# A change to a kernel

A Trainium2 kernel in raw Bass. Each change is traced through the code before it is run; then its result is given, and at the end why.

## The inputs

From the reference program:

~~~python
D_MODEL = 1024
BATCH = 1
SEQ = 256
DEPTH = 1
N_META = 16
RMS_EPS = 1e-6
N_HEADS = 16
HEAD_DIM = 64
ATTN_WIDTH = N_HEADS * HEAD_DIM
ROT_DIM = HEAD_DIM // 4
ROPE_THETA = 500000.0
IDX_HEADS = 8
IDX_DIM = 64
IDX_ROT_DIM = IDX_DIM // 4
TOPK_KEYS_MAX = 256
Q_BLOCK = 128
SSM_INNER = 2 * D_MODEL
SSM_HEAD_DIM = 64
SSM_HEADS = SSM_INNER // SSM_HEAD_DIM
SSM_GROUPS = 4
SSM_STATE = 128
CONV_WIDTH = 4
CONV_CH = SSM_INNER + 2 * SSM_GROUPS * SSM_STATE
CHUNK = 128
N_EXPERTS = 32
TOP_K = 4
EXPERT_FF = D_MODEL
SWIGLU_LIMIT = 7.0
SWIGLU_ALPHA = 1.702
N_BRANCH = 2
IN_SPLITS = (ATTN_WIDTH, ATTN_WIDTH, ATTN_WIDTH, IDX_HEADS * IDX_DIM, IDX_DIM, IDX_HEADS, SSM_INNER, SSM_INNER, SSM_GROUPS * SSM_STATE, SSM_GROUPS * SSM_STATE, SSM_HEADS, N_BRANCH * D_MODEL)
IN_WIDTH = sum(IN_SPLITS)
kernel_name = "hybrid_dsa_ssd_moe_block"
_drawn_inputs = setup_inputs
def setup_inputs(seed: int = 0) -> dict:
    key = jax.random.key(seed)
    ks = jax.random.split(key, 21)
    def nrm(k, shape, scale):
        return jax.random.normal(k, shape, jnp.float32) * scale
    dt0 = jnp.exp(jax.random.uniform(ks[6], (DEPTH, SSM_HEADS), jnp.float32) * (math.log(0.1) - math.log(0.001)) + math.log(0.001))
    return {
        'x': nrm(ks[0], (BATCH, SEQ, D_MODEL), 1.0),
        'meta_tokens': nrm(ks[1], (N_META, D_MODEL), 1.0),
        'norm1_g': 1.0 + nrm(ks[2], (DEPTH, D_MODEL), 0.05),
        'w_in': nrm(ks[3], (DEPTH, D_MODEL, IN_WIDTH), D_MODEL ** -0.5),
        'conv_w': nrm(ks[4], (DEPTH, CONV_WIDTH, CONV_CH), CONV_WIDTH ** -0.5),
        'conv_b': nrm(ks[5], (DEPTH, CONV_CH), 0.02),
        'dt_bias': dt0 + jnp.log(-jnp.expm1(-dt0)),
        'a_log': jnp.log(jax.random.uniform(ks[7], (DEPTH, SSM_HEADS), jnp.float32, 1.0, 16.0)),
        'd_skip': 1.0 + nrm(ks[8], (DEPTH, SSM_HEADS), 0.1),
        'ssm_norm_g': 1.0 + nrm(ks[9], (DEPTH, SSM_INNER), 0.05),
        'w_o_attn': nrm(ks[10], (DEPTH, ATTN_WIDTH, D_MODEL), ATTN_WIDTH ** -0.5),
        'w_o_ssm': nrm(ks[11], (DEPTH, SSM_INNER, D_MODEL), SSM_INNER ** -0.5),
        'w_out': nrm(ks[12], (DEPTH, D_MODEL, D_MODEL), D_MODEL ** -0.5),
        'norm2_g': 1.0 + nrm(ks[13], (DEPTH, D_MODEL), 0.05),
        'w_router': nrm(ks[14], (DEPTH, D_MODEL, N_EXPERTS), D_MODEL ** -0.5),
        'b_router': nrm(ks[15], (DEPTH, N_EXPERTS), 0.01),
        'w_gate_up': nrm(ks[16], (DEPTH, N_EXPERTS, D_MODEL, 2 * EXPERT_FF), D_MODEL ** -0.5),
        'b_gate_up': nrm(ks[17], (DEPTH, N_EXPERTS, 2 * EXPERT_FF), 0.02),
        'w_down': nrm(ks[18], (DEPTH, N_EXPERTS, EXPERT_FF, D_MODEL), EXPERT_FF ** -0.5),
        'b_down': nrm(ks[19], (DEPTH, N_EXPERTS, D_MODEL), 0.02),
        'final_g': 1.0 + nrm(ks[20], (D_MODEL,), 0.05),
    }
def setup_inputs(seed=0):
    import zlib
    import numpy as np
    out = dict(_drawn_inputs(seed))
    spreads = {}
    factors = {'b_gate_up': 5.693, 'b_down': 6.619}
    for name, (base, spread) in spreads.items():
        noise = np.random.default_rng([zlib.crc32(name.encode()), seed]).standard_normal(out[name].shape)
        drawn = base * np.exp(spread * noise) if base else spread * noise
        out[name] = jnp.asarray(drawn.astype(out[name].dtype))
    for name, factor in factors.items():
        out[name] = (out[name] * factor).astype(out[name].dtype)
    return out
~~~

## The kernel

This version passes the check below. Parts that the changes do not touch are left out, as marked.

~~~python
import math
import numpy as np
import concourse.bass as bass
from concourse import mybir
F32 = mybir.dt.float32
BF16 = mybir.dt.bfloat16
I32 = mybir.dt.int32
U32 = mybir.dt.uint32
ALU = mybir.AluOpType
ACT = mybir.ActivationFunctionType
AX = mybir.AxisListType
P = 128
D = 1024
SEQ = 256
N_META = 16
T_ALL = N_META + SEQ
RT = SEQ // P
KD = D // P
HEADS, HD = 16, 64
# ... lines 20 to 24 left out
SSM_INNER = 2 * D
SSM_HEADS = 32
GROUPS = 4
GH = SSM_HEADS // GROUPS
CONV_W = 4
CONV_TILES = (SSM_INNER + 2 * GROUPS * P) // P
EXPERTS = 32
TOP_K = 4
FF = D
# ... lines 34 to 36 left out
SLOTS = 64
OVERFLOW_MAX = SEQ * TOP_K // SLOTS
# ... lines 39 to 45 left out
C_Q, C_K, C_V, C_QI = 0, 1024, 2048, 3072
# ... lines 47 to 52 left out
RING = 5
FIRST_TILES = ((0, 1), (1, 2), (2, 3), (3, 4), (4, 6), (6, 8))
RAW = 2
SLOT = KD * 512
# ... lines 57 to 59 left out
def constants():
# ... lines 61 to 70 left out
    parts = {
# ... lines 72 to 77 left out
        "experts": np.tile(np.arange(EXPERTS), (P, 1)),
        "row_expert": part % EXPERTS,
        "rope": rope.reshape(P, -1),
        "codes": np.tile((EXPERTS * block + np.arange(EXPERTS)[None, :]).reshape(1, -1), (P, 1)),
        "thresholds": np.tile((SLOTS * block + 0 * np.arange(EXPERTS)[None, :]).reshape(1, -1), (P, 1)),
        "turns": np.tile(np.arange(OVERFLOW_MAX), (P, 1)),
    }
    at, where = 0, {}
# ... lines 86 to 88 left out
    return np.concatenate([a.astype(np.float32) for a in parts.values()], axis=1), where
def build(nc, x, x_t, cols_in, heads_in, w_small, w_blocks, w_router, b_router, w_gate_up, b_gate_up, w_down, b_down, final_g, out):
    table, where = constants()
    const_dram = nc.inline_tensor(table, name="const_table")
    sums_dram = nc.dram_tensor("decay_sums", (GROUPS, GH * SEQ), F32, kind="Internal")
    def mem(name, cols, dt=F32):
        return nc.alloc_sbuf_tensor(name, [P, cols], dt)
# ... lines 96 to 98 left out
    ident, tri_le, tri_lt, ones = cst("ident"), cst("tri_le"), cst("tri_lt"), mem("ones", P)[:, :]
    slots = cst("slots").rearrange("p (b s) -> p b s", b=4)
    rope_tab = cst("rope").rearrange("p (t c) -> p t c", t=3)
# ... lines 102 to 109 stand in the diff
    hnT = mem("hnT", KD * T_ALL)[:, :].rearrange("p (k t) -> p k t", k=KD)
    ssmT = mem("ssmT", 16 * SEQ)[:, :].rearrange("p (k t) -> p k t", k=16)
    arena = mem("arena", 16800)
    bias_parts = mem("bias_parts", 2 * FF, BF16)
    conv_col = [[cols1[:, w * CONV_TILES + j:w * CONV_TILES + j + 1] for j in range(CONV_TILES)] for w in range(CONV_W)]
    convb_col = [cols1[:, 96 + j:97 + j] for j in range(CONV_TILES)]
# ... lines 116 to 121 stand in the diff
            at[0] += n
            assert at[0] <= region.shape[1], (at[0], region.shape)
            return region[:, at[0] - n:at[0]]
        return carve
    def split(ap, a):
        return ap.rearrange("p (a b) -> p a b", a=a)
# ... lines 128 to 133 left out
    rstd_row, unscaled = start_rest[:, 4 * T_ALL:5 * T_ALL], split(start_rest[:, 5 * T_ALL:7 * T_ALL], RAW)
    bias_raw = early[0:EXPERTS, 0:2 * FF]
# ... lines 136 to 166 stand in the diff
    gates = split(arena[:, 0:RT * 2 * D], RT)
# ... lines 168 to 186 left out
    carve = carver(arena)
# ... lines 188 to 233 left out
    PS = nc.alloc_psum_tensor("ps", [P, 8, 512], F32)
    def bank(i):
        return PS[:, i, :]
    def wslot(name):
        n = NB[name] % RING
        return split(weights[:, n * SLOT:n * SLOT + (S_COLS if name == "S" else SLOT)], KD)
# ... lines 240 to 246 left out
    def sem(name):
        return nc.alloc_semaphore(name)
# ... lines 249 to 251 left out
    sums_in = [sem(f"sums_in{i}") for i in range(2)]
# ... lines 253 to 256 left out
    zeroed = sem("zeroed")
# ... lines 258 to 270 stand in the diff
    turn_ps, turn_ok = sem("turn_ps"), sem("turn_ok")
# ... lines 272 to 295 left out
    def loaded(eng, name):
        n = NB[name]
        eng.wait_ge(slot_in[n % RING], 16 * (n // RING + 1))
# ... lines 299 to 303 left out
    def real(t):
        return slice(N_META + P * t, N_META + P * t + P)
    block = nc.Block()
    with block:
        @block.sync
        def _(sp):
# ... lines 310 to 312 left out
            def load_held(keys):
                for e, kind, i in keys:
                    if kind == "gu":
                        at = FF * 2 * (i % 4)
                        sp.dma_start(held[e, kind, i][0], w_gate_up[e, i // 4, :, at:at + 2 * FF]).then_inc(held_in[e, kind, i], 16)
# ... lines 318 to 320 left out
            def load_down(e, i, cols=slice(0, 2 * SLOT), landed=None):
                dst = weights[:, 4 * SLOT + cols.start:4 * SLOT + cols.stop]
                sp.dma_start(dst, w_down[bass.ds(e, 1), i, :, cols].rearrange("e p n -> (e p) n")).then_inc(landed or dn_in[i], 16)
            def load_gate_up(e, i, cols=slice(0, 2 * SLOT), landed=None):
                dst = weights[:, 2 * SLOT * i + cols.start:2 * SLOT * i + cols.stop]
                sp.dma_start(dst, w_gate_up[bass.ds(e, 1), i, :, cols].rearrange("e p n -> (e p) n")).then_inc(landed or gu_in[i], 16)
# ... lines 327 to 340 stand in the diff
                    sp.dma_start(w_r, w_router[0].rearrange("(k p) n -> p k n", p=P)).then_inc(late_in, 16)
                    sp.dma_start(br_bc, b_router[0].partition_broadcast(P)).then_inc(late_in, 16)
                    sp.dma_start(bdn[0:EXPERTS, :], b_down[0]).then_inc(late_in, 16)
                    sp.dma_start(gf_bc, final_g.partition_broadcast(P)).then_inc(late_in, 16)
# ... lines 345 to 348 left out
                if name == "X4":
# ... lines 350 to 356 stand in the diff
                    sp.dma_start(const[:, :], const_dram[:, :]).then_inc(const_in, 16)
                    sp.dma_start(weights[:, 0:S_COLS], w_small).then_inc(slot_in[0], 16)
                    sp.dma_start(bc.rearrange("p i h -> p (i h)"), heads_in).then_inc(vec_in, 16)
                elif name == "X0":
                    sp.dma_start(weights[:, SLOT + SLOT // 2:2 * SLOT], w_blocks[0, :, SLOT // 2:]).then_inc(slot_in[1], 16)
                else:
                    at = n % RING * SLOT
                    sp.dma_start(weights[:, at:at + SLOT], w_blocks[n - 1]).then_inc(slot_in[n % RING], 16)
            def load_expert(u, e, peeled=False):
# ... lines 366 to 369 left out
                for kind, parts, load, freed, counts in (("gu", GU_PARTS, load_gate_up, gu_free, KD), ("dn", DN_PARTS, load_down, dn_free, 4)):
                    per = KD // parts
                    for i in range(parts):
# ... lines 373 to 378 left out
                        width = 2 * SLOT // per
# ... lines 380 to 423 left out
            sp.wait_ge(out_in, 16 * RT)
# ... lines 425 to 431 stand in the diff
                pool.wait_ge(bias_part, 2 * i + 1)
                pool.tensor_copy(bias_parts[EXPERTS * i:EXPERTS * i + EXPERTS, :], bias_part16)
# ... lines 434 to 459 stand in the diff
                return pe.transpose(dst, src, ident[0:src.shape[0], 0:src.shape[0]])
            def small_proj():
                loaded(pe, "S")
                for t in range(3):
                    rows = real(t) if t < 2 else slice(0, N_META)
# ... lines 465 to 469 left out
            for j in range(CONV_TILES):
# ... lines 471 to 484 left out
                if j == 0:
                    pe.wait_ge(sums_ok, 4)
                    pe.matmul(bank(0)[:, 0:T_ALL], ones, squares[0][:, 0:T_ALL], start=True, stop=True).then_inc(sums_ps, 1)
                if j == RAW:
                    small_proj()
                if j == 9:
# ... lines 491 to 574 stand in the diff
                    mm = pe.matmul(bank(2 + n % 4), hnT[:, k, real(t)], wslot(name)[:, k, :], start=(k == 0), stop=(k == KD - 1))
# ... lines 576 to 587 left out
            def at(i):
# ... lines 589 to 596 left out
            def turn_keys(ks):
                for k in ks:
                    turned([(slice(0, N_META), kraw[0:N_META, 2, P * k:P * k + P]), (real(0), kraw[:, 0, P * k:P * k + P]),
                            (real(1), kraw[:, 1, P * k:P * k + P])])
# ... lines 601 to 613 stand in the diff
            index_scores(0, range(4), 0, 6)
# ... lines 615 to 924 left out
        def _(act_e):
            chain = [0]
            def link(ins):
                chain[0] += 1
                ins.then_inc(act_chain, 1)
                act_e.wait_ge(act_chain, chain[0])
            def act_f(o, i, f, **kw):
                return nc.scalar.activation(o, i, f, **kw)
            def copy(o, i):
                return nc.scalar.activation(o, i, ACT.Copy)
# ... lines 935 to 940 left out
            act_f(rstd_row, bank(0)[:, 0:T_ALL], ACT.Sqrt, scale=1.0 / D, bias=stat[:, 8:9]).then_inc(root1, 1)
            act_e.wait_ge(small_ps, 1)
            copy(small[:, 0:2, :].rearrange("p t c -> p (t c)"), bank(0)[:, 0:208])
            copy(small[0:N_META, 2, :], bank(0)[0:N_META, 208:312]).then_inc(small_ok, 1)
            act_e.wait_ge(dt_dve, 1)
# ... lines 946 to 948 left out
            act_f(dt_l, dt_e, ACT.Ln, bias=ones[:, 0:1]).then_inc(dt_act, 1)
# ... lines 950 to 995 stand in the diff
            def half(v, c, t):
                return v[:, t, 512 * c:512 * c + 512]
            def turned(m, b, d, cols):
                act_e.wait_ge(turn_ps, m + 1)
                copy(d, bank(b)[:, cols]).then_inc(turn_ok, 1)
            def relu(n, banks, width):
# ... lines 1002 to 1004 left out
                act_f(split(relu_b[:, n % 2, 0:2 * width], 2), PS[:, banks:banks + 2, 0:width], ACT.Relu, scale=HD ** -0.5).then_inc(relu_ok, 1)
            def keys_turned(ks):
                for k in ks:
# ... lines 1008 to 1016 stand in the diff
            copy(qiT[:, 0, :], bank(6)[:, SEQ:2 * SEQ]).then_inc(turn_ok, 1)
# ... lines 1018 to 1144 left out
        def _(dve):
            V = nc.vector
            chain = [0]
            def link(ins):
                chain[0] += 1
                ins.then_inc(dve_chain, 1)
                dve.wait_ge(dve_chain, chain[0])
# ... lines 1152 to 1171 left out
            def conv(j):
                dve.wait_ge(conv_ps, j + 1)
                if j >= 3:
                    dve.wait_ge(xbc_ok, j - 2)
# ... lines 1176 to 1180 left out
                for back in range(1, CONV_W):
                    i = V.scalar_tensor_tensor(out=ca[:, back:], in0=ps[:, 0:T_ALL - back], scalar=conv_col[3 - back][j],
                                               in1=ca[:, back:], op0=ALU.mult, op1=ALU.add)
# ... lines 1184 to 1189 stand in the diff
                    dve.wait_ge(vec_in, 16)
                    link(V.tensor_tensor(dt_x, small[:, :, 72:104], bc[:, 0, :].unsqueeze(1).broadcast_to([P, 3, 32]), ALU.add))
                    V.scalar_tensor_tensor(out=dt_n, in0=dt_x, scalar=-1.0, in1=dt_x, op0=ALU.mult, op1=ALU.min).then_inc(dt_dve, 1)
                conv(j)
                if j == RAW + 1:
                    dve.wait_ge(dt_act, 1)
                    V.scalar_tensor_tensor(out=dtv, in0=dt_x, scalar=0.0, in1=dt_l, op0=ALU.max, op1=ALU.add).then_inc(dt_dve, 1)
                    dve.wait_ge(dt_dve, 2)
                    V.scalar_tensor_tensor(out=adt, in0=dtv, scalar=-1.0, in1=ea_log.unsqueeze(1).broadcast_to([P, 3, 32]),
# ... lines 1199 to 1275 stand in the diff
                v4 = v.rearrange("p t (h e) -> p t h e", h=n_heads)
# ... lines 1277 to 1284 left out
                V.tensor_tensor(b, tmp[2], tmp[3], ALU.add).then_inc(rope_ok, 1)
# ... lines 1286 to 1294 left out
            def add_index_heads(n, t, heads_of):
                keys = P * (t + 1)
                dve.wait_ge(relu_ok, n + 1)
                for i in heads_of:
                    for o in range(2):
                        w = small[:, t, 64 + 2 * i + o:65 + 2 * i + o]
                        first = 512 * o + keys * (i - heads_of[0])
# ... lines 1302 to 1516 left out
def laid_out(inputs):
    w_in = np.asarray(inputs["w_in"])[0].reshape(KD, P, -1)
    o_ssm, o_attn, w_out = (np.asarray(inputs[n])[0] for n in ("w_o_ssm", "w_o_attn", "w_out"))
    def block(name):
# ... lines 1521 to 1526 left out
        at = C_QI if name == "QI" else base + 512 * i
        return w_in[:, :, at:at + 512]
    def rows(a):
        return a.transpose(1, 0, 2).reshape(P, -1)
    gate_up = np.asarray(inputs["w_gate_up"])[0].reshape(EXPERTS, GU_PARTS, KD // GU_PARTS, P, 2 * FF)
# ... lines 1532 to 1545 stand in the diff
        "w_down": down.transpose(0, 1, 3, 2, 4).reshape(EXPERTS, DN_PARTS, P, 2 * SLOT),
    }
def kernel(**inputs):
# ... lines 1549 to 1554 left out
    for name in _INS:
        a = _np.ascontiguousarray(laid[name])
        arrays[f"in_{name}_dram"] = a
        args.append(nc.dram_tensor(f"in_{name}_dram", a.shape, _mybir.dt.from_np(a.dtype), kind="ExternalInput").ap())
    args.append(nc.dram_tensor("out_dram", (1, SEQ, D), _mybir.dt.float32, kind="ExternalOutput").ap())
# ... lines 1560 to 1562 left out
~~~

## The check

Each version is built for the chip and then run in the instruction-level simulator with its race detector on. The run must end, and the outputs must be finite and agree with the reference within bounds. A version can fail by a data race, a semaphore race, a deadlock, NaN or inf, wrong values, a read of memory that it has not written, or a refusal by the build. The simulator fills memory that was never written with NaN and refuses most reads of bytes that still belong to an earlier tile.

## Change 1, to the kernel above

~~~diff
--- before.py
+++ after.py
@@ -102,8 +102,8 @@
     weights = mem("weights", (RING + 1) * SLOT)
     last_slot = weights[:, RING * SLOT:]
     hrow = mem("hrow", RT * D)[:, :].rearrange("p (t d) -> p t d", t=RT)
-    cols = mem("cols", P + 24)
-    cols1, cols2 = cols[:, 0:P], cols[:, P:P + 24]
+    cols = mem("cols", P + 40)
+    cols1, cols2 = cols[:, 0:P], cols[:, P:P + 40]
     small_t = mem("small", 3 * 104)
     small = small_t[:, :].rearrange("p (t c) -> p t c", t=3)
     stat = mem("stat", 64)
@@ -116,6 +116,7 @@
     g1_col = [cols1[:, 120 + k:121 + k] for k in range(KD)]
     ssmg_cols = cols2[:, 0:16]
     g2_cols = cols2[:, 16:24]
+    skip_col = [cols2[:, 24 + j:25 + j] for j in range(16)]
     def carver(region, start=0):
         at = [start]
         def carve(n):
@@ -136,31 +137,29 @@
     bias_part16 = early[0:EXPERTS, 2 * FF:3 * FF].bitcast(BF16)
     carve = carver(arena)
     xbcT = split(carve(CONV_TILES * T_ALL), CONV_TILES)
-    conv_acc = split(carve(3 * T_ALL), 3)
-    bc = split(carve(3 * 32), 3)
-    dt_x, dt_n, dt_e, dt_l, dtv, adt, wdec = (split(carve(96), 3) for _ in range(7))
-    ea_log = carve(32)
-    acs = split(carve(6 * 32), 6)
-    eacs = split(carve(2 * 32), 2)
-    cdec = carve(32)
+    yT = split(carve(4 * SEQ), 4)
     xr = split(carve(2 * 512), 2)
     xdt = split(carve(2 * 512), 2)
-    xsk = split(carve(2 * 512), 2)
-    br = split(carve(2 * P), 2)
-    cbm = split(carve(2 * P), 2)
-    ss_y = carve(16)
-    argm = split(carve(2 * 512), 2)
-    yrow = split(carve(2 * 512), 2)
+    decay1 = split(carve(GH * P), GH)
+    cb = carve(3 * P + SEQ)
     sums_bc = [carve(GH * SEQ), hrow.rearrange("p t d -> p (t d)")]
+    sums_meta = [split(carve(2 * SEQ), 2) for _ in range(2)]
+    conv_acc_flat = carve(3 * T_ALL)
+    conv_acc = split(conv_acc_flat, 3)
+    decay_meta = split(conv_acc_flat[:, 0:2 * SEQ], 2)
+    xm, xdt_meta = conv_acc_flat[:, 512:640], conv_acc_flat[:, 640:768]
+    bc = split(carve(2 * 32), 2)
+    dt_x, dt_n, dt_e, dt_l, dtv, adt = (split(carve(96), 3) for _ in range(6))
+    ea_log = carve(32)
+    acs = split(carve(4 * 32), 4)
+    neg_acs = split(carve(2 * 32), 2)
     acs_rows = carve(SEQ)
-    carve_last = carver(last_slot)
-    xm = carve_last(512)
-    xdec = carve_last(512)
-    xmdec = carve_last(512)
-    prev = split(carve_last(2 * 512), 2)
-    gated = carve_last(512)
-    tanh_z = carve_last(512)
-    square_junk = carve_last(512)
+    rstd_y = acs_rows
+    to_end = carve(32)
+    dt_meta, to_end_meta = carve(8), carve(8)
+    decay0 = split(last_slot[:, 0:GH * SEQ], GH)
+    y_square = last_slot[:, 2048:3072]
+    gated = last_slot[:, 3072:4096]
     carve = carver(arena)
     kraw = split(carve(3 * D), 3)
     qiraw = split(carve(RT * 512), RT)
@@ -258,13 +257,12 @@
     dt_dve, dt_act, acs_ps = sem("dt_dve"), sem("dt_act"), sem("acs_ps")
     conv_ps, conv_ok, xbc_ok = sem("conv_ps"), sem("conv_ok"), sem("xbc_ok")
     dve_chain, act_chain, pool_chain = sem("dve_chain"), sem("act_chain"), sem("pool_chain")
-    xrow_ps, xrow_ok, bcb_ps, brow_ok, cbm_ok = sem("xrow_ps"), sem("xrow_ok"), sem("bcb_ps"), sem("brow_ok"), sem("cbm_ok")
+    xrow_ps, xrow_ok, cb_ps, cb_copied, cb_masked = sem("xrow_ps"), sem("xrow_ok"), sem("cb_ps"), sem("cb_copied"), sem("cb_masked")
     rows_ok, sums_out, arg_ok, exp_ok, decay_ok = sem("rows_ok"), sem("sums_out"), sem("arg_ok"), sem("exp_ok"), sem("decay_ok")
     pool_x = sem("pool_x")
     z_ps, tanh_ok, z_used = sem("z_ps"), sem("tanh_ok"), sem("z_used")
-    state_ps, state_ok = sem("state_ps"), sem("state_ok")
-    yd_ps, yo_ps, y_read = sem("yd_ps"), sem("yo_ps"), sem("y_read")
-    y_ok, ysq_ok, yn_ok, yT_ps, ssmT_ok = sem("y_ok"), sem("ysq_ok"), sem("yn_ok"), sem("yT_ps"), sem("ssmT_ok")
+    yd_ps, y_read, y_ok, ysq_ok, ysq_sum = sem("yd_ps"), sem("y_read"), sem("y_ok"), sem("ysq_ok"), sem("ysq_sum")
+    gsum_ps, groot_ok, ssmT_ok = sem("gsum_ps"), sem("groot_ok"), sem("ssmT_ok")
     proj_ps, proj_ok = sem("proj_ps"), sem("proj_ok")
     kmeta_ps, kmeta_ok = sem("kmeta_ps"), sem("kmeta_ok")
     rope_ok = sem("rope_ok")
@@ -327,14 +325,18 @@
             lower, upper = slice(0, SLOT), slice(SLOT, 2 * SLOT)
             def load_sums(g):
                 sp.dma_start(sums_bc[g % 2], sums_dram[g:g + 1, :].partition_broadcast(P)).then_inc(sums_in[g % 2], 16)
+                for q in range(4):
+                    sp.dma_start(sums_meta[g % 2][32 * q:32 * q + 32, :, :],
+                                 sums_dram[g].rearrange("(r q c) -> q r c", r=2, q=4)[q].partition_broadcast(32)).then_inc(sums_in[g % 2], 16)
             for n, name in enumerate(BLOCKS):
-                if name == "QI":
+                if name == "Z2":
                     sp.wait_ge(sums_out, 16)
                     load_sums(0)
                     load_sums(1)
                 if name in ("K0", "K1"):
                     g = 2 + int(name[1])
-                    sp.wait_ge(arg_ok, 4 * g - 4)
+                    sp.wait_ge(arg_ok, 3 * g - 3)
+                    sp.wait_ge(exp_ok, 4 * g - 4)
                     load_sums(g)
                 if name == "WO0":
                     sp.wait_ge(pv_ps, PAIRS)
@@ -350,7 +352,7 @@
                     sp.wait_ge(hnT_ok, KD)
                     sp.dma_start(bias_raw, b_gate_up[0]).then_inc(bias_in, 16)
                 if name == "Q0":
-                    sp.wait_ge(arg_ok, 4 * GROUPS)
+                    sp.wait_ge(arg_ok, 3 * GROUPS)
                     sp.dma_start(hrow, x[0].rearrange("(t p) d -> p t d", p=P)).then_inc(hrow_in, 16)
                 if name == "S":
                     sp.dma_start(weights[:, SLOT:SLOT + SLOT // 2], w_blocks[0, :, 0:SLOT // 2]).then_inc(x0_in, 16)
@@ -425,7 +427,7 @@
         @block.gpsimd
         def _(pool):
             def per_head(v):
-                return v.unsqueeze(2).broadcast_to([v.shape[0], GH, HD])
+                return v.unsqueeze(2).broadcast_to([v.shape[0], v.shape[1], HD])
             pool.wait_ge(bias_in, 16)
             for i in range(3):
                 pool.tensor_copy(bias_part16, bias_raw).then_inc(bias_part, 1)
@@ -434,26 +436,24 @@
                 pool.tensor_tensor(bias_raw, bias_raw, bias_part16, ALU.subtract).then_inc(bias_part, 1)
                 pool.wait_ge(bias_part, 2 * i + 2)
             pool.wait_ge(vec_in, 16)
-            pool.wait_ge(dt_dve, 5)
+            pool.wait_ge(dt_act, 3)
+            def add_squares(g):
+                pool.wait_ge(ysq_ok, g + 1)
+                pool.tensor_tensor(y_square[:, 0:512], y_square[:, 0:512], y_square[:, 512:1024], ALU.add).then_inc(ysq_sum, 1)
+                pool.wait_ge(ysq_sum, 2 * g + 1)
+                pool.tensor_tensor(y_square[:, 0:256], y_square[:, 0:256], y_square[:, 256:512], ALU.add).then_inc(ysq_sum, 1)
             for g in range(GROUPS):
-                hs = slice(GH * g, GH * g + GH)
+                if g:
+                    add_squares(g - 1)
+                    pool.wait_ge(yd_ps, g)
                 for t in range(RT):
                     pool.wait_ge(xrow_ok, 3 * g + t + 1)
-                    if g:
-                        pool.wait_ge(yd_ps, 2 * g)
-                        pool.wait_ge(y_ok, 2 * g)
                     pool.tensor_tensor(xdt[:, t].rearrange("p (h e) -> p h e", h=GH), xr[:, t].rearrange("p (h e) -> p h e", h=GH),
-                                       per_head(dtv[:, t, hs]), ALU.mult).then_inc(pool_x, 1)
-                    pool.tensor_tensor(xsk[:, t].rearrange("p (h e) -> p h e", h=GH), xr[:, t].rearrange("p (h e) -> p h e", h=GH),
-                                       per_head(bc[:, 2, hs]), ALU.mult).then_inc(pool_x, 1)
-                    if t == 0:
-                        if g:
-                            pool.wait_ge(state_ps, 2 * g)
-                        pool.tensor_tensor(xdec.rearrange("p (h e) -> p h e", h=GH), xr[:, t].rearrange("p (h e) -> p h e", h=GH),
-                                           per_head(wdec[:, 0, hs]), ALU.mult).then_inc(pool_x, 1)
+                                       per_head(dtv[:, t, GH * g:GH * g + GH]), ALU.mult).then_inc(pool_x, 1)
                 pool.wait_ge(xrow_ok, 3 * g + 3)
-                pool.tensor_tensor(xmdec[0:N_META].rearrange("p (h e) -> p h e", h=GH), xm[0:N_META].rearrange("p (h e) -> p h e", h=GH),
-                                   per_head(wdec[0:N_META, 2, hs]), ALU.mult).then_inc(pool_x, 1)
+                pool.tensor_tensor(xdt_meta.rearrange("p (h e) -> p h e", h=2), xm.rearrange("p (h e) -> p h e", h=2),
+                                   per_head(dt_meta[:, 2 * g:2 * g + 2]), ALU.mult).then_inc(pool_x, 1)
+            add_squares(GROUPS - 1)
         @block.tensor
         def _(pe):
             def turn(dst, src):
@@ -491,84 +491,100 @@
                     pe.wait_ge(const_in, 16)
                     pe.wait_ge(dt_dve, 3)
                     pe.wait_ge(small_ok, 1)
-                    for t in range(3):
-                        n = P if t < 2 else N_META
-                        pe.matmul(bank(0)[:, 32 * t:32 * t + 32], tri_le[0:n, :], adt[0:n, t, :], start=True, stop=True)
-                        pe.matmul(bank(0)[:, 96 + 32 * t:128 + 32 * t], ones[0:n, :], adt[0:n, t, :], start=True, stop=True)
-                    for t in range(RT):
-                        mm = pe.matmul(bank(0)[0:32, 192 + P * t:192 + P * t + P], adt[:, t, :], tri_le, start=True, stop=True)
-                    mm.then_inc(acs_ps, 1)
-            def z_proj(g, t):
-                if g or t:
-                    pe.wait_ge(z_used, 2 * g + t)
+                    pe.matmul(bank(0)[:, 0:32], tri_le, adt[:, 0, :], start=True, stop=True)
+                    pe.matmul(bank(0)[:, 32:64], ones, adt[:, 0, :], start=True, stop=False)
+                    pe.matmul(bank(0)[:, 32:64], tri_le, adt[:, 1, :], start=False, stop=True)
+                    pe.matmul(bank(0)[:, 64:96], tri_le[0:N_META, :], adt[0:N_META, 2, :], start=True, stop=True)
+                    pe.matmul(bank(0)[:, 96:128], ones[0:N_META, :], adt[0:N_META, 2, :], start=True, stop=True)
+                    pe.matmul(bank(0)[0:32, 128:256], adt[:, 0, :], tri_le, start=True, stop=True)
+                    pe.matmul(bank(0)[0:32, 256:384], adt[:, 0, :], ones, start=True, stop=False)
+                    pe.matmul(bank(0)[0:32, 256:384], adt[:, 1, :], tri_le, start=False, stop=True).then_inc(acs_ps, 1)
+            def z_tile(g, j):
                 for k in range(KD):
-                    mm = pe.matmul(bank(7), hnT[:, k, real(t)], wslot(f"Z{g}")[:, k, :], start=(k == 0), stop=(k == KD - 1))
-                mm.then_inc(z_ps, 1)
-            def y_diag(g, t):
-                pe.wait_ge(decay_ok, 4 * g + 2 * t + 2)
-                pe.wait_ge(pool_x, 6 * g + (1 if t == 0 else 4))
-                if g or t:
-                    pe.wait_ge(y_read, 2 * g + t)
-                for q in range(GH):
-                    mm = pe.matmul(bank(6)[:, HD * q:HD * q + HD], argm[:, q // 4, P * (q % 4):P * (q % 4) + P],
-                                   xdt[:, t, HD * q:HD * q + HD], start=True, stop=True)
+                    mm = pe.matmul(bank(6 + j // 2)[:, SEQ * (j % 2):SEQ * (j % 2) + SEQ], wslot(f"Z{g}")[:, k, P * j:P * j + P],
+                                   hnT[:, k, N_META:T_ALL], start=(k == 0), stop=(k == KD - 1))
+                if j % 2:
+                    mm.then_inc(z_ps, 1)
+            def group_sums(g):
+                pe.wait_ge(ysq_sum, 2 * g + 2)
+                pe.wait_ge(xrow_ok, 3 * min(g + 2, GROUPS))
+                pe.matmul(bank(4)[:, 0:SEQ], ones, y_square[:, 0:SEQ], start=True, stop=True).then_inc(gsum_ps, 1)
+            def y_group(g):
+                if g:
+                    pe.wait_ge(y_read, 4 * g)
+                else:
+                    pe.wait_ge(rows_ok, 1)
+                for j in range(4):
+                    heads_of = [(o, 2 * j + o, slice(HD * (2 * j + o), HD * (2 * j + o) + HD)) for o in range(2)]
+                    out_ = [bank(j // 2)[64 * o:64 * o + 64, SEQ * (j % 2):SEQ * (j % 2) + SEQ] for o in range(2)]
+                    if j == 0:
+                        pe.wait_ge(pool_x, 3 * g + 1)
+                        pe.wait_ge(decay_ok, 4 * g + 1)
+                    elif j == 2:
+                        pe.wait_ge(decay_ok, 4 * g + 4)
+                    for o, h, hc in heads_of:
+                        pe.matmul(out_[o], xdt[:, 0, hc], decay0[:, h, :], start=True, stop=False)
+                    if j == 0:
+                        pe.wait_ge(pool_x, 3 * g + 2)
+                        pe.wait_ge(decay_ok, 4 * g + 2)
+                    for o, h, hc in heads_of:
+                        pe.matmul(out_[o][:, P:SEQ], xdt[:, 1, hc], decay1[:, h, :], start=False, stop=False)
+                    if j == 0:
+                        pe.wait_ge(pool_x, 3 * g + 3)
+                        pe.wait_ge(decay_ok, 4 * g + 3)
+                    for o, h, hc in heads_of:
+                        q, i = h % 4, h // 4
+                        mm = pe.matmul(out_[o], xdt_meta[32 * q:32 * q + N_META, HD * i:HD * i + HD],
+                                       decay_meta[32 * q:32 * q + N_META, i, :], start=False, stop=True)
                 mm.then_inc(yd_ps, 1)
-            def y_turn(g):
-                for t in range(RT):
-                    pe.wait_ge(yn_ok, 2 * g + t + 1)
-                    for j in range(4):
-                        mm = turn(bank(t)[:, P * j:P * j + P], yrow[:, t, P * j:P * j + P])
-                    mm.then_inc(yT_ps, 1)
-            pe.wait_ge(xbc_ok, 4)
-            pe.wait_ge(dt_act, 2)
-            pe.wait_ge(conv_ok, CONV_TILES - 1)
             for g in range(GROUPS):
+                loaded(pe, f"Z{g}")
+                pe.wait_ge(*((z_used, 2 * g - 1) if g else (conv_ok, 20)))
+                z_tile(g, 0)
+                z_tile(g, 1)
                 if g:
                     pe.wait_ge(xrow_ok, 3 * g)
+                    pe.wait_ge(cb_copied, g)
+                    pe.wait_ge(groot_ok, g - 1)
+                else:
+                    pe.wait_ge(conv_ok, CONV_TILES)
+                    pe.wait_ge(xbc_ok, 4)
                 for t in range(RT):
                     for j in range(4):
                         mm = turn(bank(4 + t)[:, P * j:P * j + P], xbcT[:, 4 * g + j, real(t)])
                     mm.then_inc(xrow_ps, 1)
+                for i in range(2):
+                    for q in range(4):
+                        mm = pe.matmul(bank(2)[32 * q:32 * q + 32, HD * i:HD * i + HD], xbcT[:, 4 * g + 2 * i + q // 2, 0:32],
+                                       ident[:, HD * (q % 2):HD * (q % 2) + HD], start=True, stop=True)
+                if g == 0:
+                    pe.wait_ge(xbc_ok, CONV_TILES)
+                for q in range(4):
+                    mm = pe.matmul(bank(2)[32 * q:32 * q + 32, P:P + SEQ], xbcT[:, 16 + g, 0:32], xbcT[:, 20 + g, N_META:T_ALL],
+                                   start=True, stop=True)
+                mm.then_inc(xrow_ps, 1)
                 if g:
-                    pe.wait_ge(state_ok, 2 * g)
-                for j in range(4):
-                    mm = turn(bank(2)[0:N_META, P * j:P * j + P], xbcT[:, 4 * g + j, 0:N_META])
-                mm.then_inc(xrow_ps, 1)
-                pe.wait_ge(*((cbm_ok, g) if g else (xbc_ok, CONV_TILES)))
-                turn(bank(3)[:, 0:P], xbcT[:, 16 + g, real(0)])
-                turn(bank(3)[0:N_META, P:2 * P], xbcT[:, 16 + g, 0:N_META])
+                    pe.wait_ge(cb_masked, 2 * g)
                 for t in range(RT):
-                    mm = pe.matmul(bank(3)[:, 256 + P * t:384 + P * t], xbcT[:, 16 + g, real(t)], xbcT[:, 20 + g, real(t)],
+                    mm = pe.matmul(bank(3)[:, SEQ * t:SEQ * t + SEQ - P * t], xbcT[:, 16 + g, real(t)], xbcT[:, 20 + g, N_META + P * t:T_ALL],
                                    start=True, stop=True)
-                mm.then_inc(bcb_ps, 1)
-                loaded(pe, f"Z{g}")
-                z_proj(g, 0)
+                mm.then_inc(cb_ps, 1)
                 if g:
-                    pe.wait_ge(xrow_ok, 3 * g + 3)
-                    y_turn(g - 1)
-                pe.wait_ge(xrow_ok, 3 * g + 3)
-                pe.wait_ge(brow_ok, g + 1)
-                pe.wait_ge(pool_x, 6 * g + 6)
-                pe.matmul(bank(2), br[0:N_META, 1, :], xmdec[0:N_META, :], start=True, stop=True).then_inc(state_ps, 1)
-                y_diag(g, 0)
-                pe.wait_ge(state_ok, 2 * g + 1)
+                    pe.wait_ge(z_used, 2 * g)
+                z_tile(g, 2)
                 if g:
-                    pe.wait_ge(ssmT_ok, 2 * g)
-                pe.matmul(bank(0), xbcT[:, 20 + g, real(0)], prev[:, 0, :], start=True, stop=True).then_inc(yo_ps, 1)
-                pe.matmul(bank(2), br[:, 0, :], xdec, start=True, stop=True).then_inc(state_ps, 1)
-                z_proj(g, 1)
-                y_diag(g, 1)
-                pe.wait_ge(state_ok, 2 * g + 2)
-                pe.matmul(bank(1), xbcT[:, 20 + g, real(1)], prev[:, 1, :], start=True, stop=True).then_inc(yo_ps, 1)
+                    group_sums(g - 1)
+                z_tile(g, 3)
+                y_group(g)
             step = [0]
             def rows_proj(name, t):
                 n = step[0]
                 step[0] += 1
                 loaded(pe, name)
                 if n == 0:
-                    pe.wait_ge(y_read, 2 * GROUPS)
-                    pe.wait_ge(z_used, 2 * GROUPS)
-                    pe.wait_ge(state_ok, 2 * GROUPS)
+                    pe.wait_ge(xrow_ok, 3 * GROUPS)
+                    pe.wait_ge(cb_copied, GROUPS)
+                    pe.wait_ge(cb_masked, 2 * GROUPS)
                 if n >= 4:
                     pe.wait_ge(proj_ok, n - 3)
                 for k in range(KD):
@@ -601,13 +617,16 @@
             def turn_queries(k):
                 turned([(at(2 * i + t), qraw[:, t, P * (k + i):P * (k + i) + P]) for i in range(2) for t in range(RT)])
             rows_proj("QI", 0)
-            y_turn(GROUPS - 1)
+            group_sums(GROUPS - 1)
             rows_proj("QI", 1)
+            pe.wait_ge(groot_ok, GROUPS)
             rows_proj("K0", 0)
+            pe.wait_ge(z_used, 2 * GROUPS)
+            pe.wait_ge(y_read, 4 * GROUPS)
             pe.wait_ge(rope_ok, 2)
             turned([(at(t), kidup[:, t, :]) for t in range(RT)] + [(at(2 + t), qiraw[:, t, 0:P]) for t in range(RT)])
             turned([(at(2 * i + t), qiraw[:, t, P * (i + 1):P * (i + 1) + P]) for i in range(2) for t in range(RT)])
-            pe.wait_ge(ssmT_ok, 2 * GROUPS)
+            pe.wait_ge(ssmT_ok, 4 * GROUPS)
             turned([(at(t), qiraw[:, t, 3 * P:4 * P]) for t in range(RT)])
             rows_proj("K0", 1)
             pe.wait_ge(turn_ok, 3)
@@ -950,46 +969,66 @@
             for j in range(CONV_TILES):
                 act_e.wait_ge(conv_ok, j + 1)
                 act_f(xbcT[:, j, :], conv_acc[:, j % 3, :], ACT.Silu, bias=convb_col[j]).then_inc(xbc_ok, 1)
+                if j == 16:
+                    act_e.wait_ge(dt_dve, 4)
+                    for q in range(4):
+                        copy(dt_meta[32 * q:32 * q + 32, :], dtv[0:32, 2, q:32:4])
+                        i = copy(to_end_meta[32 * q:32 * q + 32, :], to_end[0:32, q:32:4])
+                    i.then_inc(dt_act, 1)
                 if j == 11:
                     act_e.wait_ge(acs_ps, 1)
-                    copy(acs.rearrange("p a b -> p (a b)"), bank(0)[:, 0:192]).then_inc(dt_act, 1)
-                    copy(acs_rows[0:32, :], bank(0)[0:32, 192:192 + SEQ]).then_inc(rows_ok, 1)
+                    copy(acs.rearrange("p a b -> p (a b)"), bank(0)[:, 0:128]).then_inc(dt_act, 1)
+                    act_f(neg_acs.rearrange("p a b -> p (a b)"), bank(0)[:, 0:64], ACT.Copy, scale=-1.0)
+                    copy(acs_rows[0:32, :], bank(0)[0:32, 128:128 + SEQ]).then_inc(rows_ok, 1)
                     act_e.wait_ge(rows_ok, 1)
                     act_e.dma_start(sums_dram.rearrange("g (h c) -> (g h) c", h=GH), acs_rows[0:32, :]).then_inc(sums_out, 16)
-            act_e.wait_ge(dt_dve, 4)
-            act_e.wait_ge(dt_act, 2)
-            act_f(eacs, acs[:, 0:2, :], ACT.Exp)
-            act_f(cdec, acs[:, 3, :], ACT.Exp)
-            act_f(wdec, wdec, ACT.Exp).then_inc(dt_act, 1)
-            def y_square(g, t):
-                act_e.wait_ge(y_ok, 2 * g + t + 1)
-                link(act_f(square_junk, yrow[:, t, :], ACT.Square, accum_out=ss_y[:, 2 * (g % 4) + t:2 * (g % 4) + t + 1]))
-                act_e.wait_ge(act_chain, chain[0])
-                act_f(ss_y[:, 8 + 2 * g + t:9 + 2 * g + t], ss_y[:, 2 * g + t:2 * g + t + 1], ACT.Sqrt,
-                      scale=1.0 / 512, bias=stat[:, 8:9]).then_inc(ysq_ok, 1)
+            def decay_exp(g, rows, first, last):
+                d = (decay0, decay1)[rows]
+                for h in range(first, last):
+                    i = act_f(d[:, h, :], d[:, h, :], ACT.Exp, bias=neg_acs[:, rows, GH * g + h:GH * g + h + 1])
+                i.then_inc(exp_ok, 1)
+            def decays(g):
+                act_e.wait_ge(arg_ok, 3 * g + 1)
+                decay_exp(g, 0, 0, 4)
+                act_e.wait_ge(arg_ok, 3 * g + 2)
+                decay_exp(g, 1, 0, GH)
+                act_e.wait_ge(sums_in[g % 2], 16 * 5 * (g // 2 + 1))
+                act_e.wait_ge(*((yd_ps, g) if g else (xbc_ok, CONV_TILES)))
+                for i in range(2):
+                    e = act_f(decay_meta[:, i, :], sums_meta[g % 2][:, i, :], ACT.Exp, bias=to_end_meta[:, 2 * g + i:2 * g + i + 1])
+                e.then_inc(exp_ok, 1)
+                act_e.wait_ge(arg_ok, 3 * g + 3)
+                decay_exp(g, 0, 4, GH)
+            def squared(g):
+                act_e.wait_ge(y_ok, g + 1)
+                if g:
+                    act_e.wait_ge(gsum_ps, g)
+                act_f(y_square, yT.rearrange("p j t -> p (j t)"), ACT.Square).then_inc(ysq_ok, 1)
+            def rooted(g):
+                act_e.wait_ge(gsum_ps, g + 1)
+                act_e.wait_ge(*((ssmT_ok, 4 * g) if g else (sums_out, 16)))
+                act_f(rstd_y, bank(4)[:, 0:SEQ], ACT.Sqrt, scale=1.0 / 512, bias=stat[:, 8:9]).then_inc(groot_ok, 1)
             for g in range(GROUPS):
+                decays(g)
+                if g:
+                    squared(g - 1)
                 for t in range(RT):
                     act_e.wait_ge(xrow_ps, 3 * g + t + 1)
                     if g:
-                        act_e.wait_ge(pool_x, 6 * g)
+                        act_e.wait_ge(pool_x, 3 * g)
                     copy(xr[:, t, :], bank(4 + t)).then_inc(xrow_ok, 1)
                 act_e.wait_ge(xrow_ps, 3 * g + 3)
-                copy(xm[0:N_META, :], bank(2)[0:N_META, :]).then_inc(xrow_ok, 1)
-                act_e.wait_ge(bcb_ps, g + 1)
-                copy(br[:, 0, :], bank(3)[:, 0:P])
-                copy(br[0:N_META, 1, :], bank(3)[0:N_META, P:2 * P]).then_inc(brow_ok, 1)
-                for t in range(RT):
-                    for hf in range(2):
-                        act_e.wait_ge(arg_ok, 4 * g + 2 * t + hf + 1)
-                        act_f(argm[:, hf, :], argm[:, hf, :], ACT.Exp).then_inc(exp_ok, 1)
-                    if t == 0:
-                        act_e.wait_ge(state_ps, 2 * g + 1)
-                        copy(prev[:, 0, :], bank(2)).then_inc(state_ok, 1)
-                    act_e.wait_ge(z_ps, 2 * g + t + 1)
-                    act_f(tanh_z, bank(7), ACT.Tanh, scale=0.5).then_inc(tanh_ok, 1)
-                    if t:
-                        for tt in range(RT):
-                            y_square(g, tt)
+                copy(xm, bank(2)[:, 0:P]).then_inc(xrow_ok, 1)
+                if g:
+                    act_e.wait_ge(decay_ok, 4 * g)
+                copy(cb[:, 3 * P:3 * P + SEQ], bank(2)[:, P:P + SEQ]).then_inc(cb_copied, 1)
+                for hf in range(2):
+                    act_e.wait_ge(z_ps, 2 * g + hf + 1)
+                    if g:
+                        act_e.wait_ge(y_ok, g)
+                    act_f(gated[:, 512 * hf:512 * hf + 512], bank(6 + hf), ACT.Tanh, scale=0.5).then_inc(tanh_ok, 1)
+                    if g and hf == 0:
+                        rooted(g - 1)
             def projected(n, d):
                 act_e.wait_ge(proj_ps, n + 1)
                 copy(d, bank(2 + n % 4)).then_inc(proj_ok, 1)
@@ -1008,9 +1047,11 @@
                     turned(3 + k, (6, 7, 0, 1)[k % 4], kT[:, k, :], slice(0, T_ALL))
             def queries_turned(j):
                 turned(3 + KD + j, j % 2, qT[:, 2 * j:2 * j + 2, :].rearrange("p k t -> p (k t)"), slice(0, 512))
+            squared(GROUPS - 1)
             projected(0, qiraw[:, 0, :])
+            rooted(GROUPS - 1)
             projected(1, qiraw[:, 1, :])
-            act_e.wait_ge(ssmT_ok, 2 * GROUPS)
+            act_e.wait_ge(ssmT_ok, 4 * GROUPS)
             projected(2, half(kraw, 0, 0))
             act_e.wait_ge(turn_ps, 1)
             copy(kiT, bank(6)[:, 0:SEQ])
@@ -1184,6 +1225,17 @@
                     if back < CONV_W - 1:
                         link(i)
                 i.then_inc(conv_ok, 1)
+            def decay_args(g, n):
+                hs = slice(GH * g, GH * g + GH)
+                rows, first, last, col = ((0, 0, 4, 0), (1, 0, GH, P), (0, 4, GH, 0))[n]
+                dve.wait_ge(dt_act, 2)
+                dve.wait_ge(sums_in[g % 2], 16 * 5 * (g // 2 + 1))
+                if g:
+                    dve.wait_ge(yd_ps, g)
+                d = (decay0, decay1)[rows][:, first:last, :]
+                V.tensor_tensor(d, sums_bc[g % 2].rearrange("p (h c) -> p h c", h=GH)[:, first:last, col:SEQ],
+                                acs[:, rows, hs][:, first:last].unsqueeze(2).broadcast_to([P, last - first, SEQ - col]),
+                                ALU.min).then_inc(arg_ok, 1)
             for j in range(CONV_TILES):
                 if j == RAW:
                     dve.wait_ge(small_ok, 1)
@@ -1199,77 +1251,50 @@
                                            op0=ALU.mult, op1=ALU.mult).then_inc(dt_dve, 1)
                 if j == 14:
                     dve.wait_ge(dt_act, 2)
-                    V.tensor_tensor(wdec, acs[:, 3:6, :], acs[:, 0:3, :], ALU.subtract).then_inc(dt_dve, 1)
-            dve.wait_ge(dt_act, 3)
-            V.tensor_tensor(wdec, wdec, dtv, ALU.mult).then_inc(dt_dve, 1)
-            def per_head(v):
-                return v.unsqueeze(2).broadcast_to([P, GH, HD])
-            def heads(v):
-                return v.rearrange("p (h e) -> p h e", h=GH)
-            def decay_args(g, t):
-                dve.wait_ge(sums_in[g % 2], 16 * (g // 2 + 1))
-                for hf in range(2):
-                    n = 4 * g + 2 * t + hf
-                    if n >= 2:
-                        dve.wait_ge(yd_ps, 2 * g + t)
-                    for q in range(4):
-                        h = GH * g + 4 * hf + q
-                        at = SEQ * (4 * hf + q) + P * t
-                        i = V.tensor_scalar(argm[:, hf, P * q:P * q + P], sums_bc[g % 2][:, at:at + P], acs[:, t, h:h + 1], 0.0,
-                                            ALU.subtract, ALU.min)
-                    i.then_inc(arg_ok, 1)
-            def decay_times_cb(g, t):
-                for hf in range(2):
-                    dve.wait_ge(exp_ok, 4 * g + 2 * t + hf + 1)
-                    V.tensor_tensor(split(argm[:, hf, :], 4), split(argm[:, hf, :], 4),
-                                    cbm[:, t, :].unsqueeze(1).broadcast_to([P, 4, P]), ALU.mult).then_inc(decay_ok, 1)
-            def y_sum(g, t):
-                hs = slice(GH * g, GH * g + GH)
-                dve.wait_ge(tanh_ok, 2 * g + t + 1)
-                V.scalar_tensor_tensor(out=gated, in0=tanh_z, scalar=1.0, in1=bank(7), op0=ALU.add, op1=ALU.mult).then_inc(z_used, 1)
-                dve.wait_ge(yo_ps, 2 * g + t + 1)
+                    V.tensor_tensor(to_end[0:32, :], acs[0:32, 3, :], acs[0:32, 2, :], ALU.subtract).then_inc(dt_dve, 1)
+                if j in (21, 22, 23):
+                    decay_args(0, j - 21)
+            def decay_products(g):
+                dve.wait_ge(cb_ps, g + 1)
+                V.tensor_tensor(split(cb[:, 0:4 * P], 2)[:, :, 0:P], split(bank(3), 2)[:, :, 0:P],
+                                tri_le.unsqueeze(1).broadcast_to([P, 2, P]), ALU.mult).then_inc(cb_masked, 1)
+                V.tensor_copy(cb[:, P:2 * P], bank(3)[:, P:2 * P]).then_inc(cb_masked, 1)
+                dve.wait_ge(cb_masked, 2 * g + 2)
+                dve.wait_ge(cb_copied, g + 1)
+                for n, (d, c, width) in enumerate(((decay0[:, 0:4, :], cb[:, 0:SEQ], SEQ), (decay1, cb[:, SEQ:SEQ + P], P),
+                                                   (decay_meta, cb[:, 3 * P:3 * P + SEQ], SEQ), (decay0[:, 4:GH, :], cb[:, 0:SEQ], SEQ))):
+                    dve.wait_ge(exp_ok, 4 * g + n + 1)
+                    V.tensor_tensor(d, d, c.unsqueeze(1).broadcast_to([P, d.shape[1], width]), ALU.mult).then_inc(decay_ok, 1)
+            def gate_z(g, hf):
+                dve.wait_ge(tanh_ok, 2 * g + hf + 1)
+                v = gated[:, 512 * hf:512 * hf + 512]
+                V.scalar_tensor_tensor(out=v, in0=v, scalar=1.0, in1=bank(6 + hf), op0=ALU.add, op1=ALU.mult).then_inc(z_used, 1)
+            def y_sum(g):
+                dve.wait_ge(yd_ps, g + 1)
+                for j in range(4):
+                    V.scalar_tensor_tensor(out=yT[:, j, :], in0=xbcT[:, 4 * g + j, N_META:T_ALL], scalar=skip_col[4 * g + j],
+                                           in1=bank(j // 2)[:, SEQ * (j % 2):SEQ * (j % 2) + SEQ], op0=ALU.mult, op1=ALU.add).then_inc(y_read, 1)
+                dve.wait_ge(y_read, 4 * g + 4)
+                dve.wait_ge(z_used, 2 * g + 2)
+                flat = yT.rearrange("p j t -> p (j t)")
+                V.scalar_tensor_tensor(out=flat, in0=flat, scalar=0.5, in1=gated, op0=ALU.mult, op1=ALU.mult).then_inc(y_ok, 1)
+            def y_store(g):
+                dve.wait_ge(groot_ok, g + 1)
+                link(V.reciprocal(rstd_y, rstd_y))
+                for j in range(4):
+                    V.scalar_tensor_tensor(out=ssmT[:, 4 * g + j, :], in0=yT[:, j, :], scalar=ssmg_cols[:, 4 * g + j:4 * g + j + 1],
+                                           in1=rstd_y, op0=ALU.mult, op1=ALU.mult).then_inc(ssmT_ok, 1)
+            for g in range(GROUPS):
                 if g:
-                    dve.wait_ge(yT_ps, 2 * g)
-                link(V.tensor_tensor(heads(yrow[:, t, :]), heads(bank(t)), per_head(eacs[:, t, hs]), ALU.mult))
-                dve.wait_ge(yd_ps, 2 * g + t + 1)
-                i = V.tensor_tensor(yrow[:, t, :], yrow[:, t, :], bank(6), ALU.add)
-                i.then_inc(y_read, 1)
-                dve.wait_ge(y_read, 2 * g + t + 1)
-                dve.wait_ge(pool_x, 6 * g + (2 if t == 0 else 5))
-                link(V.tensor_tensor(yrow[:, t, :], yrow[:, t, :], xsk[:, t, :], ALU.add))
-                dve.wait_ge(z_used, 2 * g + t + 1)
-                V.scalar_tensor_tensor(out=yrow[:, t, :], in0=yrow[:, t, :], scalar=0.5, in1=gated, op0=ALU.mult, op1=ALU.mult)\
-                 .then_inc(y_ok, 1)
-            def y_norm(g):
-                for t in range(RT):
-                    dve.wait_ge(ysq_ok, 2 * g + t + 1)
-                    r = ss_y[:, 8 + 2 * g + t:9 + 2 * g + t]
-                    link(V.reciprocal(r, r))
-                    V.tensor_scalar(yrow[:, t, :], yrow[:, t, :], r, None, ALU.mult).then_inc(yn_ok, 1)
-            def y_store(g):
-                for t in range(RT):
-                    dve.wait_ge(yT_ps, 2 * g + t + 1)
-                    V.tensor_tensor(ssmT[:, 4 * g:4 * g + 4, P * t:P * t + P], split(bank(t), 4),
-                                    ssmg_cols[:, 4 * g:4 * g + 4].unsqueeze(2).broadcast_to([P, 4, P]), ALU.mult).then_inc(ssmT_ok, 1)
-            for g in range(GROUPS):
-                hs = slice(GH * g, GH * g + GH)
-                decay_args(g, 0)
-                dve.wait_ge(brow_ok, g + 1)
-                V.tensor_tensor(cbm, split(bank(3)[:, 256:512], 2), tri_le.unsqueeze(1).broadcast_to([P, 2, P]), ALU.mult)\
-                 .then_inc(cbm_ok, 1)
-                dve.wait_ge(cbm_ok, g + 1)
-                decay_times_cb(g, 0)
+                    for n in range(3):
+                        decay_args(g, n)
+                    y_sum(g - 1)
+                decay_products(g)
+                gate_z(g, 0)
                 if g:
                     y_store(g - 1)
-                decay_args(g, 1)
-                y_sum(g, 0)
-                dve.wait_ge(state_ok, 2 * g + 1)
-                link(V.tensor_tensor(heads(prev[:, 1, :]), heads(prev[:, 0, :]), per_head(cdec[:, hs]), ALU.mult))
-                dve.wait_ge(state_ps, 2 * g + 2)
-                V.tensor_tensor(prev[:, 1, :], prev[:, 1, :], bank(2), ALU.add).then_inc(state_ok, 1)
-                decay_times_cb(g, 1)
-                y_sum(g, 1)
-                y_norm(g)
+                gate_z(g, 1)
+            y_sum(GROUPS - 1)
             y_store(GROUPS - 1)
             def rope(v, tiles, n_heads, tab):
                 p = v.shape[0]
@@ -1532,14 +1557,15 @@
     down = np.asarray(inputs["w_down"])[0].reshape(EXPERTS, DN_PARTS, KD // DN_PARTS, P, D)
     seq = np.concatenate([np.asarray(inputs["meta_tokens"]), np.asarray(inputs["x"])[0]], axis=0)
     columns = [np.asarray(inputs[n])[0].reshape(-1, P).T for n in ("conv_w", "conv_b", "norm1_g", "ssm_norm_g", "norm2_g")]
-    heads = np.concatenate([np.asarray(inputs[n])[0] for n in ("dt_bias", "a_log", "d_skip")])
+    columns.append(np.repeat(np.asarray(inputs["d_skip"])[0], HD).reshape(-1, P).T)
+    heads = np.concatenate([np.asarray(inputs[n])[0] for n in ("dt_bias", "a_log")])
     blocks = [rows(block(name)) for name in BLOCKS[1:]]
     blocks[0] = blocks[0].reshape(P, KD, 2, 256).transpose(0, 2, 1, 3).reshape(P, SLOT)
     return {
         **inputs,
         "x_t": seq.T.reshape(2, 4, P, T_ALL).transpose(0, 2, 1, 3).reshape(2, P, 4 * T_ALL),
         "cols_in": np.concatenate(columns, axis=1),
-        "heads_in": np.broadcast_to(heads, (P, 96)),
+        "heads_in": np.broadcast_to(heads, (P, 64)),
         "w_small": rows(np.concatenate([w_in[:, :, C_KI:C_KI + 72], w_in[:, :, C_DT:C_DT + 32]], axis=2)),
         "w_blocks": np.stack(blocks),
         "w_gate_up": gate_up.transpose(0, 1, 3, 2, 4).reshape(EXPERTS, GU_PARTS, P, 2 * SLOT),
~~~

### Trace

1. The hunks in order.
- `cols` grows by 16 columns and `skip_col` is added.
- The arena and `last_slot` are carved anew: `yT`, `decay0`, `decay1`, `cb`, `sums_meta`, and `decay_meta`/`xm`/`xdt_meta` inside `conv_acc_flat`.
- Semaphores are renamed.
- `load_sums` issues five DMAs and moves from QI to Z2.
- Pool gets `add_squares` and a meta product.
- PE gets new prefix sums in bank 0, transposed z in banks 6/7, y in banks 0/1, rows in 4/5, meta in 2, CB in 3, and group sums in 4.
- ACT gets `decays`, `squared`, `rooted`.
- DVE gets `decay_args`, `decay_products`, `gate_z`, `y_sum`, `y_store`.
- The host adds `d_skip` columns and narrows `heads_in` to 64.

2. Space. The arena carve ends as follows: xbcT 6528, yT 7552, xr 8576, xdt 9600, decay1 10624, cb 11264, sums_bc[0] 13312, sums_meta 14336, conv_acc 15152, bc 15216, six dt tiles 15792, ea_log 15824, acs 15952, neg_acs 16016, acs_rows 16272, to_end 16304, the last two 16320. That is below 16800. `last_slot` holds 2048 + 1024 + 1024 = 4096 = SLOT. `cols` is 96+24+8+16+8+16 = 168 = P+40. All fit.

3. Prefix sums. Bank 0 columns 32:64 take `ones`·adt0 with start, then tri_le·adt1, so acs[1] is cumulative over both tiles. The row form in 256:384 matches. Each start clears bits only, and the accumulation it opens is finished by the next writes there. ACT copies 0:128 and 128:384. The later y write to bank 0 waits `rows_ok` 1, set by the last ACT read.

4. Does min before subtraction change values? exp(min(sum_t, acs_s) - acs_s) equals exp(min(sum_t - acs_s, 0)). The diagonal blocks are masked by `tri_le` at cb 0:128 and 256:384; cb 128:256 is the unmasked cross block. `split(bank(3), 2)[:, :, 0:P]` takes columns 0:128 and 256:384, matching the PE outputs. Values agree.

5. Meta head mapping. Bank 2 rows 32q with column block i use tile 4g+2i+q//2 and identity half q%2, so the head is 4i+q. `sums_dram` as (r q c) gives head 4r+q. `dtv[0:32, 2, q:32:4]` column 2g+i is head 8g+4i+q. In `y_group`, q=h%4 and i=h//4. All agree. Only 16 rows per quadrant enter the product, so the real tokens in rows 16 to 31 stay out.

6. Are the ACT bias operands stale? The Trainium skill's VectorE page measures a same-engine scalar read without a wait as stale, ScalarE included. `neg_acs` is followed by a later ACT copy with `rows_ok`, and ACT waits `rows_ok` 1. `to_end_meta` is followed by later xbc activations, and ACT waits `xbc_ok` 24 before its first use; these queues are strict FIFO. Closed.

7. `sums_in`: each load gives 5·16 = 80. Waits are 80 for g=0,1 and 160 for g=2,3. `load_sums(2)` waits `arg_ok` 3 and `exp_ok` 4; group 0 yields exactly 3 args and 4 exps, the third being the meta one that reads `sums_meta`. `load_sums(3)` needs 6 and 8. Only the full total is waited on, so partial counts do no harm. `hrow` is reloaded after `arg_ok` 12, the last args read.

8. Can DVE at j=21 hang on the sums? They need `sums_out`, issued by ACT at j=11, which needs PE j=9 and `dt_dve` 3. No DVE step at or after j=21 feeds that. Block order and slot-release lines are left out; `z_ps` still reaches 2g+2 per Z block as before.

9. Aliases in conv_acc. `decay_meta` is first written after `xbc_ok` 24, when every conv slot has been read. `xm` follows on ACT, `xdt_meta` after `xrow_ok` 3. For g≥1, `decay_meta` and `xdt_meta` wait `yd_ps` g and `xm` waits `pool_x` 3g. Closed.

10. PSUM in trip g=0. Bank 6 starts after `conv_ok` 20. The conv bank mapping is left out, so this one wait cannot be confirmed from print. Other banks wait `conv_ok` 24. y in banks 0/1: each 64-partition half starts with full width 256, then adds columns 128:256, then meta. The start for j=1 clears the bits of j=0 only after j=0 is complete. Meta row tiles for o=0 and o=1 write different quadrants.

11. Trip g=1. PE z tiles 0,1 wait `z_used` 1; transposes wait `xrow_ok` 3; bank 2 `cb_copied` 1; bank 3 `cb_masked` 2. `group_sums(0)` waits `ysq_sum` 2 and `xrow_ok` 6, so bank 4 is already read. At g=2 the next transpose waits `groot_ok` 1. `y_group(1)` waits `y_read` 4. Each overwritten bank is released by its last reader.

12. Is there a cycle at g=1? DVE issues args (`yd_ps` 1), then `y_sum(0)`. ACT does decays, `squared(0)` on `y_ok` 1, then row copies on `pool_x` 3. Pool sums squares, giving `ysq_sum` 2, then proceeds on `yd_ps` 1. PE reaches `group_sums(0)` before z tile 3; ACT tanh hf=0 needs `z_ps` 3, and `rooted(0)` needs `gsum_ps` 1. DVE `y_store(0)` precedes `gate_z(1,1)`, which needs `z_ps` 4, behind DVE work such as `z_used` 2 and `y_sum(0)` that stands earlier in DVE's order. No cycle. At g=3 the same counts shift: `rooted(2)` waits `ssmT_ok` 8, set in g=2.

13. Reused SBUF. `rstd_y` is `acs_rows`: `rooted(0)` waits `sums_out` 16, and later ones `ssmT_ok` 4g. `gated` is rewritten after `y_ok` g. `y_square` waits `gsum_ps` g. `yT` is read by ACT before `groot_ok`, which `y_store` awaits before the next `y_sum`. cb 384:640 waits `decay_ok` 4g.

14. Layout of the gate. z tile j lands at bank 6+j//2, columns 256·(j%2), so `gated` flat is j·256+t, as `yT` flat. The skip uses the same channel tile. Squares halve 1024 to 512 to 256 and `ones` sums partitions: 512 channels, scale 1/512.

15. The tail. `projected(0)` writes arena 3072:3584, which are xbcT tiles 11 to 13, and the new `y_sum(3)` reads tiles 12 to 15. Race? ACT's `squared(GROUPS - 1)` stands before it and waits `y_ok` 4, after those reads. `kraw` waits `ssmT_ok` 16. Bank 4 for K0 waits `groot_ok` 4; banks 6/7/0/1 wait `z_used` 8 and `y_read` 16. Closed.

16. Operands: every new DVE op takes at most one PSUM tensor, and Pool takes none. Matmul bases are 0, 32, 64, 96. Partition-shifting ACT copies move between quadrant starts. The placement of `early` and later users of `last_slot` are left out.

17. Forecast: no fault is found in the printed lines. The riskiest new access is `projected(0)` over xbcT tiles still feeding `y_sum(3)`, closed by `act_e.wait_ge(y_ok, g + 1)` in `squared(GROUPS - 1)`. What remains is the unseen conv bank mapping and the unseen early aliases. A pass is expected.

Verdict before the run: it passes the check (chance of passing: 77 in 100).

### Result

The version failed with a data race.

~~~text
PsumBankConflict: PSUM bank conflict (core 0): PE WRITE(ps) and the earlier PE WRITE(ps) both use PSUM bank 0, partitions 0-31, and nothing orders them: the earlier instruction is PE instruction #284 and engine PE is only synchronized with PE instructions through #263. PSUM collision: two Tensor Engine matmuls from different row tiles (stationary operands at SBUF partitions 0 and 64, tiling mode 32x64) write the same PSUM bank quadrant (partitions 0-63 and 0-63) without ordering. The PE array runs different row tiles of one tiling mode concurrently; on trn2 this is NRT error 1004 (PSUM_COLLISION) at 4 or more fp32 columns per matmul and silently wrong sums at 1-2 columns.
Prior Instruction I-793 :  PE Matmult wait:S[decay_ok]>=3 out=[dt.float32@ps_set:[[4096, 64], [1, 256]]] in=[dt.float32@arena_set+14336:[[16800, 16], [1, 256]], dt.float32@arena_set+14976:[[16800, 16], [1, 64]]] start_tensor_calc=False stop_tensor_calc=True tile_size=(32, 64) tile_position=(0, 0) 
Current Instruction I-799 :  PE Matmult out=[dt.float32@ps_set+256:[[4096, 64], [1, 256]]] in=[dt.float32@arena_set+1089536:[[16800, 16], [1, 256]], dt.float32@arena_set+1090176:[[16800, 16], [1, 64]]] start_tensor_calc=False stop_tensor_calc=True tile_size=(32, 64) tile_position=(64, 0) 
~~~

## Why change 1 failed

Another version passed the same check. Against the failing version:

~~~diff
--- before.py
+++ after.py
@@ -516,7 +516,7 @@
                     pe.wait_ge(rows_ok, 1)
                 for j in range(4):
                     heads_of = [(o, 2 * j + o, slice(HD * (2 * j + o), HD * (2 * j + o) + HD)) for o in range(2)]
-                    out_ = [bank(j // 2)[64 * o:64 * o + 64, SEQ * (j % 2):SEQ * (j % 2) + SEQ] for o in range(2)]
+                    out_ = [bank(j % 2)[64 * o:64 * o + 64, SEQ * (j // 2):SEQ * (j // 2) + SEQ] for o in range(2)]
                     if j == 0:
                         pe.wait_ge(pool_x, 3 * g + 1)
                         pe.wait_ge(decay_ok, 4 * g + 1)
@@ -1271,9 +1271,11 @@
                 V.scalar_tensor_tensor(out=v, in0=v, scalar=1.0, in1=bank(6 + hf), op0=ALU.add, op1=ALU.mult).then_inc(z_used, 1)
             def y_sum(g):
                 dve.wait_ge(yd_ps, g + 1)
+                if g:
+                    dve.wait_ge(ssmT_ok, 4 * g)
                 for j in range(4):
                     V.scalar_tensor_tensor(out=yT[:, j, :], in0=xbcT[:, 4 * g + j, N_META:T_ALL], scalar=skip_col[4 * g + j],
-                                           in1=bank(j // 2)[:, SEQ * (j % 2):SEQ * (j % 2) + SEQ], op0=ALU.mult, op1=ALU.add).then_inc(y_read, 1)
+                                           in1=bank(j % 2)[:, SEQ * (j // 2):SEQ * (j // 2) + SEQ], op0=ALU.mult, op1=ALU.add).then_inc(y_read, 1)
                 dve.wait_ge(y_read, 4 * g + 4)
                 dve.wait_ge(z_used, 2 * g + 2)
                 flat = yT.rearrange("p j t -> p (j t)")
~~~

The rule comes from the message and from the Trainium skill's PSUM page: two TensorE writes from different row tiles of one tiling mode into one bank and quadrant need ordering. The meta matmul in `y_group` takes `q, i = h % 4, h // 4` and reads partitions `32 * q:32 * q + N_META`. With `bank(j // 2)`, j=0, o=0 gives head 0, row tile 0, bank 0, partitions 0-63. That is I-793. j=1, o=0 gives head 2, row tile 64, same bank and partitions, columns 256:512. That is I-799, whose offset 1089536 is 64·16800 + 14336. No wait stands between them, so PE is unordered with itself.

The repair's `bank(j % 2)` with `SEQ * (j // 2)`, repeated in `y_sum`'s read, pairs j=0 with j=2 and j=1 with j=3. Heads 0 and 4 share row tile 0, heads 2 and 6 share 64, heads 1 and 5 share 32, heads 3 and 7 share 96. Each bank half now has one narrow row tile, which removes the pair rather than hiding it.

Chip harm is unclear. The skill page measured error 1004 for such writes, but four matmuls with 128 stationary rows lie between this pair, and matmuls start and complete in program order. Overlap here was not run.

The trace in hindsight. Step 10 went wrong: "Meta row tiles for o=0 and o=1 write different quadrants". It compared the two heads inside one j and assumed that settled the matter. Running j=1 gives q=2 and q=3 on the same partitions of the same bank as q=0 and q=1, since `bank(j // 2)` is 0 for both. The printed `q, i = h % 4, h // 4` and the `out_` line show this, and the cited page warns of different row tiles.

Step 13 was incomplete on `yT`. It covered ACT's read but not `y_store(g-1)`'s own DVE reads of `yT`, which `y_sum(g)` overwrites with no wait on `ssmT_ok`. The passing version adds `dve.wait_ge(ssmT_ok, 4 * g)` there. Whether the checker would have objected to that pair was not run.

Step 11's "Each overwritten bank is released by its last reader" looked at readers only, never at PE writes against PE writes.

To carry over. When a change adds matmuls whose stationary operands start at different partitions, tabulate row tile, tiling mode, bank and output quadrant for every loop trip, and look for two row tiles of one tiling mode meeting in one bank and quadrant with no wait between, even at disjoint columns.
